# A change to a kernel

A Trainium2 kernel in raw Bass. Each change is traced through the code before it is run; then its result is given, and at the end why.

## The inputs

From the reference program:

~~~python
D_MODEL = 1024
BATCH = 1
SEQ = 256
DEPTH = 2
N_A = DEPTH // 2
N_B = DEPTH - N_A
CONV_W = 3
N_HEADS = 8
HEAD_DIM = D_MODEL // N_HEADS
BLOCK = 256
TOPK = 3
Q_CHUNK = 32
ROT_DIM = HEAD_DIM // 4
ROPE_THETA = 500000.0
MEM_LEN = 256
MEM_HEADS = 4
MEM_HEAD_DIM = D_MODEL // MEM_HEADS
D_FF = ((8 * D_MODEL + 3 * 256 - 1) // (3 * 256)) * 256
EPS = 1e-6
DEPTH_2 = 1
DN_HEADS = 8
DN_HEAD_DIM = 128
DN_WIDTH = DN_HEADS * DN_HEAD_DIM
CONV_K = 5
CHUNK = 64
MLA_HEADS = 8
Q_LORA = 512
KV_LORA = 256
NOPE_DIM = 128
ROPE_DIM = 64
V_DIM = 128
QK_DIM = NOPE_DIM + ROPE_DIM
MLA_WIDTH = MLA_HEADS * V_DIM
ROPE_THETA_2 = 10000.0
Q_BLOCK = 128
N_EXPERTS = 16
CAPACITY_FACTOR = 2
D_EXPERT = 1024
N_BRANCHES = 2
N_MOD = 6
IN_SPLITS = (3 * DN_WIDTH,
             DN_WIDTH,
             2 * DN_HEADS,
             2 * DN_HEADS,
             Q_LORA,
             KV_LORA,
             ROPE_DIM,
             N_BRANCHES * D_MODEL)
N_IN = sum(IN_SPLITS)
def setup_inputs(seed=0):
    out = dict(first_inputs(seed))
    for name, value in second_inputs(seed + 1).items():
        if name != "x":
            out[name + "_2"] = value
    return out
def setup_inputs(seed=0):
    import zlib
    import numpy as np
    out = dict(_drawn_inputs(seed))
    spreads = {}
    factors = {'norm_mem': 8.0,
     'norm_memkv': 8.0,
     'norm_ffn': 3.278,
     'norm_final': 2.714,
     'kv_norm': 8.0,
     'b_mod_2': 4.165,
     'g_mix_2': 5.612,
     'a_log_2': 2.745,
     'dn_o_gain_2': 8.0,
     'q_gain_2': 8.0,
     'w_uq_2': 3.131,
     'kv_gain_2': 8.0,
     'g_ffn_2': 5.005}
    for name, (base, spread) in spreads.items():
        noise = np.random.default_rng([zlib.crc32(name.encode()), seed]).standard_normal(out[name].shape)
        drawn = base * np.exp(spread * noise) if base else spread * noise
        out[name] = __import__('jax').numpy.asarray(drawn.astype(out[name].dtype))
    for name, factor in factors.items():
        out[name] = (out[name] * factor).astype(out[name].dtype)
    return out
~~~

## The kernel

This version passes the check below. Parts that the changes do not touch are left out, as marked.

~~~python
import math
import concourse.bass as bass
import numpy as np
from concourse import mybir
ALU = mybir.AluOpType
ACT = mybir.ActivationFunctionType
F32 = mybir.dt.float32
F32R = mybir.dt.float32r
I32 = mybir.dt.int32
AX_X = mybir.AxisListType.X
P = 128
EPS = 1e-6
RING = 4
# ... lines 14 to 16 left out
BANK = 512
SEQ = 256
D = 1024
KT = D // P
# ... lines 21 to 42 left out
    def do(self, fn, *after):
        self.n += 1
        def run(e):
            for sem, value in after:
                e.wait_ge(sem, value)
            fn(e).then_inc(self.sem, 1)
        self.ops.append(run)
        return (self.sem, self.n)
# ... lines 51 to 59 left out
    def link_but_one(self, ins, last=False):
# ... lines 61 to 64 left out
def build(nc, A, out):
    sbuf_at = {}
    top = [0]
    def place(name, shape, dt, offset=None):
        size = 4 * int(np.prod(shape[1:]))
        if offset is None:
            offset = top[0]
            top[0] += (size + 31) // 32 * 32
        sbuf_at[name] = offset
        return nc.alloc_sbuf_tensor_at(name, list(shape), dt, offset=BASE + offset)
    BASE = (nc.sbuf_base + 63) // 64 * 64
    S = {n: nc.alloc_semaphore(n) for n in (
# ... lines 77 to 79 left out
    raw_in = [nc.alloc_semaphore(f"raw_in{s}") for s in range(RING)]
# ... lines 81 to 85 left out
    bank = [nc.alloc_psum_tensor(f"bank{b}", [P, BANK], F32) for b in range(8)]
    G = bank[:4]
    X = bank[4:]
# ... lines 89 to 92 left out
    ident = place("ident", [P, P], F32)
# ... lines 94 to 104 left out
    xn = place("xn", [P, TT, D], F32)
# ... lines 106 to 108 left out
    F0 = top[0]
# ... lines 110 to 114 left out
        bank = 0
    st = Stream()
    def all_used():
        return (S["chunk_used"], RING + st.n)
# ... lines 119 to 123 left out
    def finish(rows_done, rows):
        stored = nc.alloc_semaphore("stored")
        waits = [all_used(), dve_evacs(), act_evacs(), (S["pool_done"], pool.n)]
# ... lines 127 to 155 left out
        (dst, src), = parts
# ... lines 157 to 161 left out
    def load_chunks(n, source, base, beside=None):
        def run(e):
            def one(c, u):
                slot = (base + u) % RING
                m = base + c
                e.wait_ge(S["chunk_used"], m + 1)
# ... lines 168 to 177 left out
    def hi_split(e, m, slot):
# ... lines 179 to 181 left out
        e.wait_ge(S["chunk_used"], m + 1)
        w = width_of(m)
        e.activation(whi[slot][:, 0:w], raw[slot][:, 0:w], ACT.Copy).then_inc(S["hi_ready"], 1)
    def lo_split(e, m, slot):
        e.wait_ge(S["hi_ready"], m + 1)
        e.wait_ge(S["chunk_used"], m + 1)
# ... lines 188 to 195 left out
    def gemm(n, source, pe_chunk, act_chunk=None, dve_chunk=None, ready=(), act_ready=(),
# ... lines 197 to 204 left out
        st.bank = (b0 + n) % RING
# ... lines 206 to 210 left out
        def run_pe(e):
# ... lines 212 to 214 left out
            def one(c, u):
                slot = (base + u) % RING
                first = isinstance(c, int) and c == 0
# ... lines 218 to 225 left out
                pe_chunk(e, c, (u + b0) % RING, slot).then_inc(S["chunk_used"], 1)
# ... lines 227 to 235 left out
        def runner(split, chunk, waits, sem, evbase, links, chain):
            def run(e):
                def one(c, u):
                    splits(e, c, u, split)
                    if chunk is not None:
                        if isinstance(c, int) and c == 0:
                            for s_, v_ in waits:
                                e.wait_ge(s_, v_)
                        e.wait_ge(S["chunk_used"], RING + base + c + 1)
# ... lines 245 to 247 left out
                if chunk is not None and n >= 2 * RING:
                    for s_, v_ in waits:
                        e.wait_ge(s_, v_)
# ... lines 251 to 263 left out
    def chunk_in_parts(source, parts, bk=None, act_chunk=None, dve_chunk=None, act_ready=(), dve_ready=(), dve_links=0, by_dve=False, split_at=0, beside=None, apart=False):
# ... lines 265 to 270 left out
        st.bank = (bk + 1) % RING
# ... lines 272 to 284 left out
        def run_last(e):
            parts[-1](e, bk, slot).then_inc(S["chunk_used"], 1)
        def run_act(e):
            for w in act_ready:
                e.wait_ge(*w)
            e.wait_ge(S["chunk_used"], RING + base + 1)
# ... lines 291 to 293 left out
        def run_dve(e):
            for w in dve_ready:
                e.wait_ge(*w)
            e.wait_ge(S["chunk_used"], RING + base + 1)
# ... lines 298 to 301 left out
        for i, part in enumerate(parts[1:-1], 1):
# ... lines 303 to 358 left out
    def fm_part(bh, bl, f, ks=range(KT), width=256):
        def part(e, u, slot):
# ... lines 361 to 368 left out
    def tm_part(bh, bl, t, ks=range(KT), width=256):
        def part(e, u, slot):
# ... lines 371 to 379 left out
    def tm_pairs(bh, bl, pairs, width=256):
        def part(e, u, slot):
# ... lines 382 to 390 left out
    def copy_fm(dst):
        flat = dst.rearrange("p k t -> p (k t)")
        return lambda e, c, u, ch: e.activation(flat[:, bass.ds(c * BANK, BANK)], G[u][:, :], ACT.Copy)
    def copy_tm(dst, width=256, first=0):
        return lambda e, c, u, ch: e.activation(
            dst[:, :, bass.ds(first + c * width, width)],
            G[u][:, 0:TT * width].rearrange("p (t n) -> p t n", t=TT), ACT.Copy)
    def add_tm(dst, width=256):
# ... lines 399 to 402 left out
    VROWS = [("norm_mix", 16), ("norm_mem", 16), ("norm_memkv", 16), ("norm_ffn", 16),
             ("kv_norm", 8), ("conv_w", 24), ("g_mix_2", 8), ("g_ffn_2", 8), ("q_gain_2", 4),
             ("kv_gain_2", 2), ("dn_o_gain_2", 1), ("c_2", 8)]
    vat, r = {}, 0
    for n_, k_ in VROWS:
        vat[n_] = r
# ... lines 409 to 415 stand in the diff
    mix_in = nc.alloc_semaphore("first_gain_in")
    x_in = nc.alloc_semaphore("x_in")
    pos_in = nc.alloc_semaphore("positions_in")
    ang = place("ang", [P, 4, SEQ], F32, offset=sbuf_at["a_hi"] + 16384)
    pos_f = place("pos_f", [P, 2, SEQ], F32, offset=sbuf_at["a_hi"] + 20480)
    angles = place("angles", [P, 4, SEQ], F32, offset=sbuf_at["a_lo"] + 16384)
    pos_i = place("pos_i", [P, 2, SEQ], I32, offset=sbuf_at["a_lo"] + 20480)
# ... lines 423 to 425 left out
    act.raw(lambda e: e.dma_start(vrow[0:16, 0, :], A["norm_mix"].rearrange("a (k p) -> (a k) p", p=P)).then_inc(mix_in, 16))
    def load_vectors(e):
        for n_, k_ in VROWS[1:]:
            src = A[n_]
            flat = src.rearrange(" ".join("abc"[:len(src.shape)]) + " -> (" + " ".join("abc"[:len(src.shape)]) + ")")
            e.dma_start(vrow[vat[n_]:vat[n_] + k_, 0, :], flat.rearrange("(k p) -> k p", p=P)).then_inc(misc, 16)
# ... lines 432 to 443 stand in the diff
    t_eps = pool.do(lambda e: e.memset(eps[:, 0:1], 128 * EPS), t)
    pool.do(lambda e: e.memset(ident[:, :], 0.0))
    t = pool.do(lambda e: e.memset(swap1[:, :], 0.0))
    t_id = pool.do(lambda e: e.affine_select(out=ident[:, :], in_=ident[:, :], compare_op=ALU.not_equal,
# ... lines 448 to 456 left out
    for n_ in range(4):
        dve.raw(lambda e, n_=n_: e.memset(small[:, 164 + n_:165 + n_], 0.0).then_inc(S["chunk_used"], 1))
    act.do(lambda e: e.activation(small[:, 160:161], neg_half[:, 0:1], ACT.Square), t_nh)
    for n_ in range(4):
        dve.raw(lambda e, n_=n_: e.memset(small[:, 179 + n_:180 + n_], 0.0).then_inc(S["act_evac"], 1))
        dve.raw(lambda e, n_=n_: e.memset(small[:, 168 + n_:169 + n_], 0.0).then_inc(S["dve_evac"], 1))
        dve.raw(lambda e, n_=n_: e.memset(small[:, 172 + n_:173 + n_], 0.0).then_inc(S["lo_ready"], 1))
# ... lines 464 to 467 left out
    def rstd_rows(src, ready, width, half=None, by_act=False):
        s0 = (slot_of["n"] % 8) * 8
        slot_of["n"] += 1
        ss, rs = small[:, s0:s0 + 2], small[:, s0 + 2:s0 + 4]
        a_ = dve.do(lambda e: e.tensor_tensor_reduce(
# ... lines 473 to 487 left out
    def norm_rows(src, ready, half=None, by_act=False):
        rs, t = rstd_rows(src, ready, D, half, by_act)
# ... lines 490 to 492 left out
    def turn_rows(src, ready, by_pair=None):
# ... lines 494 to 505 left out
    def split_features(toks, gain, free, into=None, behind=None):
# ... lines 507 to 554 left out
    def attention(heads, kts, scale, score, v, pbuf, ptbuf, ready, causal=None, free=(), vector=None, beside=None, behind=None, ahead=None):
# ... lines 556 to 635 left out
        tp = softmax(0, ts)
# ... lines 637 to 675 left out
    KEEP = F0 + 43072
    MW = D // 4
    cw = place("cw", [P, KT, 64], F32, offset=F0 + 41024)
    csil = place("csil", [P, KT], F32, offset=KEEP + 256)
    mrow = place("mrow", [P, MW], F32, offset=KEEP + 288)
    bcol = place("bcol", [P, 48], F32, offset=KEEP + 1312)
    bpair = place("bpair", [P, 16], F32, offset=KEEP + 1504)
    xgain, xbias = small[:, 140:148], small[:, 148:156]
    mod_used = nc.alloc_semaphore("mod_used")
    side_in = [nc.alloc_semaphore(f"mod_in{s}") for s in range(RING)]
# ... lines 686 to 688 left out
    def mod_load(v_, j):
        n_ = MOD_ORDER.index(v_)
        def load(e):
            if n_:
                e.wait_ge(mod_used, 4 * (n_ - 1) + j + 1)
            e.dma_start(side[j][:, :, :], A["w_mod_2"][0].rearrange("(k p) n -> p k n", p=P)
                        [:, 2 * j:2 * j + 2, v_ * D:(v_ + 1) * D]).then_inc(side_in[j], 16)
        return load
    def modulate(v_, j):
        n_ = MOD_ORDER.index(v_)
# ... lines 699 to 714 left out
                t = dve.do(lambda e: e.tensor_tensor(mrow[:, :], mrow[:, :], G[3][:, 0:MW], ALU.add), done, t_mod["row"])
# ... lines 716 to 718 left out
    mem_in = nc.alloc_semaphore("mem_in")
# ... lines 720 to 722 left out
    for t_ in range(TT):
# ... lines 724 to 744 left out
    for j in range(2):
        tp_ = pool.do(lambda e, j=j: e.tensor_copy(pos_f[:, j, :], pos_i[:, j, :]), (pos_in, 48))
        t = pool.do(lambda e, j=j: e.tensor_scalar(ang[:, 0, :], pos_f[:, j, :], invf[:, j:j + 1], None, ALU.mult), tp_, t)
        for q, shift in ((0, 0.25), (1, 0.0)):
# ... lines 749 to 751 left out
            for part, (a_, b_) in zip((TP1, TP2, TP3), ((0, 2), (2, 3), (3, 2))):
                t = pool.do(lambda e, p_=part, b_=b_: e.tensor_scalar(ang[:, b_, :], ang[:, 1, :], -p_, None, ALU.mult), t)
                t = pool.do(lambda e, a_=a_, b_=b_: e.tensor_tensor(ang[:, b_, :], ang[:, b_, :], ang[:, a_, :], ALU.add), t)
# ... lines 755 to 758 left out
    def copy_bc(first):
        return lambda e, c, u, ch: e.activation(bc_flat[:, (first + c) * BANK:(first + c + 1) * BANK], G[u][:, :], ACT.Copy)
    gemm(4, cols(W), fm_chunk(h_hi, h_lo), act_chunk=copy_bc(0), ready=[th])
    sp.raw(load_vectors)
    sp.raw(load_mem)
# ... lines 764 to 778 stand in the diff
    mem_rows = norm_rows(mem, [(mem_in, 16), th], by_act=True)
    gemm(4, cols(W, first=D), fm_chunk(h_hi, h_lo), act_chunk=copy_bc(4))
    t_bc = act_evacs()
# ... lines 782 to 804 left out
    gemm(4, cols(W, first=2 * D), fm_chunk(h_hi, h_lo), dve_chunk=conv_chunk, dve_links=9,
         dve_ready=[t_bc, t_z0, t_vcol])
# ... lines 807 to 810 left out
    for j, (tab, n_) in enumerate(((rope1, ROT), (rope2, P))):
# ... lines 812 to 877 left out
    down_bank = nc.alloc_semaphore("down_bank")
    down_n = {"n": 0}
    def down(n, source, beside, held):
# ... lines 881 to 884 left out
        def chunk(e, c, u, slot):
# ... lines 886 to 888 left out
            for kb in ([(kk, b) for b in DOWN_BANKS for kk in range(2)] if last else
                       [(kk, b) for kk in range(2) for b in DOWN_BANKS]):
                kk, b = kb
# ... lines 892 to 911 left out
    def gemm_straight(n, source, chunk, beside, held=0):
        base = st.n
        load_chunks(n, source, base, beside)
        def run_pe(e):
            for c in range(n):
                e.wait_ge(S["hi_ready"], base + c + 1)
                e.wait_ge(S["lo_ready"], RING + base + c + 1)
                chunk(e, c, c % RING, (base + c) % RING).then_inc(S["chunk_used"], 1)
# ... lines 920 to 927 left out
    def rope_fm(buf, tiles, tab, swap, rows, ready, tmp, first=0, between=None):
# ... lines 929 to 931 left out
        for j in range(n):
            kk = min(2, tiles - 2 * j)
# ... lines 934 to 993 left out
    to = attention(8, 1, 128 ** -0.5, score1, vv, (pb0, pb1), ptb, [t_q, t1, t_causal],
                   causal=causal, free=[all_used()], vector=0, beside={h: lambda: next(memory_side) for h in range(8)})
    gemm(4, cols(A["moba_w_o"][0]), tm_chunk(a_hi, a_lo), dve_chunk=add_tm(x), ready=[to])
    mem_attention(1, (h_hi, h_lo), h2, lambda k: keys2[k // 6][:, k % 6, :], 4)
    A0 = sbuf_at["a_hi"]
    XN = sbuf_at["xn"]
    mem_done = [all_used(), dve_evacs(), act_evacs()]
# ... lines 1001 to 1004 left out
    dtb = place("dtb", [P, 2, 16], F32, offset=KEEP + 128)
    mexp = place("mexp", [P, D], F32, offset=F0 + 8192)
# ... lines 1007 to 1017 stand in the diff
    def modulation_prepare():
        after = [all_used(), dve_evacs()]
        row = t_mod["row"]
        t0 = dve.do(lambda e: e.memset(mexp[:, :], 0.0), *after)
        for c in range(4):
            cs = slice(32 * c, 32 * c + 32)
            t1 = dve.do(lambda e, c=c, cs=cs: e.tensor_copy(mexp[cs, c * MW:(c + 1) * MW], mrow[cs, :]), t0, row)
        t = dve.do(lambda e: e.tensor_reduce(srow[:, :], ident[:, :].rearrange("p (c v) -> p v c", c=4), AX_X, ALU.add), t_id, *after)
        for j, v_ in enumerate((2, 5)):
            t2 = dve.do(lambda e, j=j, v_=v_: e.tensor_scalar(sel[:, j, :], ones[:, :], srow[:, v_:v_ + 1], None, ALU.mult), t)
        return row, t1, t2
    def modulation_rows(prepared):
# ... lines 1030 to 1038 stand in the diff
                mcol[:, j, :].rearrange("p (c h) -> p c h", h=2), src,
                bcol[:, 8 * v_:8 * v_ + 8].rearrange("p (c h) -> p c h", h=2), ALU.add), tp)
            if gain:
# ... lines 1042 to 1052 stand in the diff
            for hf in range(2):
                b = 1 + hf
                hs = slice(hf * BANK, (hf + 1) * BANK)
# ... lines 1056 to 1064 left out
    def gained(t_, hf, xs, tok):
        hs = slice(hf * BANK, (hf + 1) * BANK)
        b = 2 * t_ + hf
        bank_free[b] = [act.do(lambda e: e.activation(G[b][:, :], xs, ACT.Square, scale=D ** -0.5, accum_out=sum_at(0, t_, hf)), tok)]
        t_y[t_, hf] = dve.do(lambda e: e.tensor_tensor(xn[:, t_, hs], xs, gfin[:, hs], ALU.mult), tok, (gfin_in, 48))
# ... lines 1070 to 1106 left out
    for t_ in range(TT):
        t_x0 = dve.do(lambda e, t_=t_: e.tensor_scalar(x[:, t_, :], xn[:, t_, :], roots[:, t_:t_ + 1], None, ALU.mult), t_root1, th)
    Win = A["w_in_2"][0]
    S0 = sbuf_at["w_mod0"]
# ... lines 1111 to 1164 left out
    conv_silu = nc.alloc_semaphore("conv_silu")
# ... lines 1166 to 1229 left out
        return chunk_in_parts(cols(Win, first=C_Z + c * 256), [tm_part(h_hi, h_lo, t_, ks_) for t_ in range(TT) for ks_ in np.array_split(range(KT), pieces // 2)],
                              act_chunk=lambda e, c_, u, ch: e.activation(
                                  zs[:, :, c * 256:(c + 1) * 256], G[u][:, :].rearrange("p (t n) -> p t n", t=TT),
                                  ACT.Copy if c < 2 else ACT.Silu),
                              act_ready=[mod_done], bk=bk)
# ... lines 1235 to 1242 left out
        cs = slice(64 * b, 64 * b + 64)
        t_swap2 = half_swap(swap2[cs, cs], ROPE_2, t)
    gemm(3, cols(Win, first=C_CQ), fm_chunk(h_hi, h_lo), act_chunk=lat_evac, ready=[th], act_ready=[th, t_x0])
# ... lines 1246 to 1248 left out
        dst = slot[:, 0:KT * 96].rearrange("p (k n) -> p k n", k=KT)
# ... lines 1250 to 1267 left out
    for t_ in range(TT):
        tp = pe.do(lambda e, t_=t_: e.transpose(X[2][:, t_ * 96:t_ * 96 + 96], krab[:, t_ * P:(t_ + 1) * P], ident[0:96, 0:96]),
                   t_krab, xfree[2])
# ... lines 1271 to 1302 left out
    for t_ in range(TT):
        tp = pe.do(lambda e, t_=t_: e.transpose(X[3][:, t_ * P:(t_ + 1) * P], krT[:, t_, :, :].rearrange("p a n -> p (a n)"), ident[:, :]),
                   t_krT, xfree[3])
# ... lines 1306 to 1310 left out
    def uq_chunk(e, c, u, slot):
        e.wait_ge(*(xfree_at[c] if c < 3 else (S["act_evac"], ea_uq + c - 2)))
        w_hi, w_lo = (w[slot][:, 0:4 * 384].rearrange("p (k n) -> p k n", k=4) for w in (whi, wlo))
        pairs = [(G[u][:, hh * SEQ:(hh + 1) * SEQ], lambda w, k, hh=hh: w[:, k, 2 * P * hh:2 * P * hh + P]) for hh in range(2)]
        pairs.append((X[c % 3][:, 0:SEQ], lambda w, k: w[:, k, P:2 * P]))
        for dst, of in pairs:
# ... lines 1317 to 1326 left out
    rotated_in = [nc.alloc_semaphore(f"rotated_in{c}") for c in range(4)]
# ... lines 1328 to 1331 left out
        dst, v = uq_views(c, slot)
# ... lines 1333 to 1345 left out
    def ukv(c, b):
        def chunk(e, c_, u, slot):
            e.wait_ge(*free_of_b)
            for hh in range(2):
                dst = G[u][:, hh * SEQ:(hh + 1) * SEQ]
                for k in range(2):
                    a_ = k * BANK + hh * 256
# ... lines 1353 to 1374 left out
    tp = pe.do(lambda e: e.matmul(X[2][:, 0:SEQ], swap2[:, :], krr[:, :], start=True, stop=True), t_krr, t_swap2, xfree[2])
# ... lines 1376 to 1378 left out
        cs = slice(64 * b, 64 * b + 64)
        dve.do(lambda e, b=b, cs=cs: e.tensor_tensor(krz[b][cs, :], krr[cs, :], krt[cs, :], ALU.add), t, t_l)
# ... lines 1381 to 1399 left out
    for b in range(2):
        cs = slice(64 * b, 64 * b + 64)
        pool.do(lambda e, b=b, cs=cs: e.memset(blk[cs, cs], 1.0), t)
        pool.do(lambda e, b=b, cs=cs: e.memset(hal[cs, b, :], 1.0), t)
        t2 = pool.do(lambda e, b=b, cs=cs: e.memset(tri[cs, :, cs], 1.0), t)
        pool.do(lambda e, cs=cs: e.affine_select(out=id64[cs, :], in_=id64[cs, :], compare_op=ALU.not_equal,
                                                 fill=1.0, base=0, pattern=[[-1, CH]], channel_multiplier=1), t2)
        pool.do(lambda e, cs=cs: e.affine_select(out=tri[cs, 0, cs], in_=tri[cs, 0, cs], compare_op=ALU.is_ge,
                                                 fill=0.0, base=0, pattern=[[1, CH]], channel_multiplier=-1), t2)
        pool.do(lambda e, cs=cs: e.affine_select(out=tri[cs, 1, cs], in_=tri[cs, 1, cs], compare_op=ALU.is_ge,
                                                 fill=0.0, base=0, pattern=[[-1, CH]], channel_multiplier=1), t2)
# ... lines 1411 to 1415 left out
        for d_ in range(2):
            v_ = msk[cs, 0, d_, :].rearrange("p (n s) -> p n s", s=2)
# ... lines 1418 to 1421 left out
        for l in range(6):
            sz = 2 ** (l + 1)
            v_ = lev[cs, l, :].rearrange("p (n s) -> p n s", s=sz)
# ... lines 1425 to 1435 left out
    def place_of(d_, step):
        c = step if d_ == 0 else 3 - step
        return c // 2, c % 2, slice(64 * (c % 2), 64 * (c % 2) + 64), slice(c * 64, c * 64 + 64)
# ... lines 1439 to 1459 left out
        for t_ in range(TT):
# ... lines 1461 to 1811 left out
    def sig_tm(dst, func, first=0):
# ... lines 1813 to 1855 left out
        gemm(1, cols(Win, first=col0 + c * 256), tm_chunk(h_hi, h_lo), act_chunk=sig_tm(dst, func, c * 256), act_ready=list(free))
# ... lines 1857 to 1901 left out
        st.bank = (b + 1) % RING
# ... lines 1903 to 1928 left out
        for n_ in range(3):
# ... lines 1930 to 1948 left out
    def ga_part(c):
        pairs = [(t_, k) for t_ in range(TT) for k in range(KT)]
        return chunk_in_parts(cols(Win, first=C_G + c * 256), [tm_pairs(h_hi, h_lo, pairs[a_:b_]) for a_, b_ in ((0, 5), (5, 10), (10, 16))],
                              split_at=1 if c < 3 else None, act_chunk=lambda e, c_, u, ch: sig_tm(ga, ACT.Sigmoid, c * 256)(e, 0, u, ch), act_ready=group[0].done)
# ... lines 1953 to 1973 left out
    class OutNorm:
# ... lines 1975 to 2013 left out
        def features(self, j, bk, *free):
# ... lines 2015 to 2021 left out
            at = 8 * (1 - self.grp) + 2 * j
# ... lines 2023 to 2054 left out
    def dn_part(e, dst, slot, ks, ts=range(TT)):
# ... lines 2056 to 2099 left out
        for kk in range(2):
# ... lines 2101 to 2108 left out
        tp = turn_columns(merged, c, X[c], t_in, xfree[c])
# ... lines 2110 to 2118 left out
    rw_in = nc.alloc_semaphore("router_in")
# ... lines 2120 to 2131 left out
        tp = pe.do(lambda e: e.matmul(X[3][:, 0:N_EXP], ones[:, :], aff[:, 0, 0, :], start=True, stop=True), t_b, xfree[3])
# ... lines 2133 to 2137 left out
    for c in range(1, 4):
        half = chunk_in_parts(cols(A["w_o_dn_2"][0], first=c * 256),
# ... lines 2140 to 2147 left out
        for _ in half:
            pass
        t_merge[c] = dve_evacs()
# ... lines 2151 to 2162 stand in the diff
            for j in range(4):
                yield "w_gate_2", x_, j
            for j in range(4):
                yield "w_up_2", x_, j
            if x_:
                for j in range(4):
# ... lines 2169 to 2178 stand in the diff
        e.dma_start(rw[:, :, :], A["w_router_2"][0].rearrange("(k p) n -> p k n", p=P)).then_inc(rw_in, 16)
        for n_ in range(3):
            load_expert(e, n_)
    sp.raw(early_experts)
    def next_experts(c):
        def run(e):
            if c == 2:
                e.wait_ge(*t_gated)
            for n_ in ((3, 4), (5,), (6,))[c]:
                load_expert(e, n_)
# ... lines 2189 to 2192 left out
    mk_ = place("mk_", [E, SEQ], F32, offset=sbuf_at["rope2"] + 1024)
# ... lines 2194 to 2207 left out
        for t_ in range(TT):
# ... lines 2209 to 2218 left out
        tp = turn_columns(x, c, X[b], t_in, xfree[b])
# ... lines 2220 to 2241 left out
        for t_ in range(TT):
# ... lines 2243 to 2247 left out
    def out_part(ks):
        def part(e, u, slot):
# ... lines 2250 to 2282 left out
    rs, rq = small[:, 136:138], small[:, 138:140]
    t = dve.do(lambda e: e.tensor_reduce(rq, ssq, AX_X, ALU.add), *t_sq)
    t = dve.do(lambda e: e.tensor_scalar(rq, rq, 1.0 / D, EPS, ALU.mult, ALU.add), t)
    t_rs = pool.do(lambda e: e.tensor_tensor(rs, rq, neg_half[:, 0:2], ALU.pow), t, t_nh, pool_last())
    xeT = place("xeT", [P, KT, E * C], F32, offset=F0 + 8192)
    ye = place("ye", [P, 2, D], F32, offset=sbuf_at["h_hi"])
    Sa = place("Sa", [P, TT, E * C], F32R, offset=sbuf_at["rope1"])
    SG = place("SG", [P, TT, E * C], F32, offset=sbuf_at["h_hi"])
    mkT = rwg[:, 0:TT, :]
# ... lines 2292 to 2304 stand in the diff
    rows_hi(0)
    l3 = lambda t_: X[2 + t_][:, 0:E]
    col3 = lambda v_: v_.rearrange("p (t a) -> p t a", a=1).broadcast_to((P, TT, E))
    a0, a1 = aff[:, 0, :, :], aff[:, 1, :, :]
    for t_ in range(TT):
        t = dve.do(lambda e, t_=t_: e.scalar_tensor_tensor(out=a0[:, t_, :], in0=l3(t_), scalar=rs[:, t_:t_ + 1], in1=cE,
                                                           op0=ALU.mult, op1=ALU.add), t_rs, t_log, t_cE)
# ... lines 2312 to 2321 left out
    for t_ in range(TT):
        tp = pe.do(lambda e, t_=t_: e.transpose(X[1][0:E, t_ * P:(t_ + 1) * P], a0[:, t_, :], ident[:, :]), t_aff, xfree[1])
# ... lines 2324 to 2327 left out
    for r_ in range(C // 8):
        a_, b_ = r_ % 2, (r_ + 1) % 2
# ... lines 2330 to 2333 left out
    for t_ in range(TT):
        tp = pe.do(lambda e, t_=t_: e.transpose(X[1][:, t_ * E:(t_ + 1) * E], mk_[:, t_ * P:(t_ + 1) * P], ident[0:E, 0:E]),
                   t_mk, xfree[1])
    t_mkT = xfree[1] = act.do(lambda e: e.activation(mkT, X[1][:, 0:TT * E].rearrange("p (t n) -> p t n", t=TT), ACT.Copy), tp)
    t = dve.do(lambda e: e.tensor_tensor_scan(ps, mk_[:, :], zr[:, :], 0.0, ALU.add, ALU.add), t_mk, t_z0r)
    for t_ in range(TT):
        tp = pe.do(lambda e, t_=t_: e.transpose(X[0][:, t_ * E:(t_ + 1) * E], ps[:, t_ * P:(t_ + 1) * P], ident[0:E, 0:E]), t, xfree[0])
# ... lines 2341 to 2343 left out
    H = E // 2
    half = lambda buf, t_, hf: buf[:, t_, hf * H * C:(hf + 1) * H * C].rearrange("p (e c) -> p e c", e=H)
    by_half = lambda v_, t_, hf: v_[:, t_, hf * H:(hf + 1) * H].rearrange("p (e a) -> p e a", a=1).broadcast_to((P, H, C))
    t_S = {}
    for hf in range(2):
        for t_ in range(TT):
# ... lines 2350 to 2368 stand in the diff
    def first_gate(j, gathered):
        def run(e):
            e.wait_ge(*gathered)
            expert_chunk(e, "w_gate_2", 0, j, XG[0][:, 0:W4], lambda k: xeT[:, k, 0:C])
        pe.raw(run)
    for n_, (hf, k) in enumerate((hf, k) for hf in range(2) for k in range(KT)):
        b = 1 + n_ % 3
# ... lines 2376 to 2382 stand in the diff
        xfree[b] = xe_at[k]
        if n_ in (2, 4, 6, 8):
            first_gate(n_ // 2 - 1, xe_at[min(n_ - 1, KT - 1)])
    e4 = lambda buf, t_: buf[:, t_, :].rearrange("p (e c) -> p e c", e=E)
    for t_ in range(TT):
        t_SG = dve.do(lambda e, t_=t_: e.tensor_tensor(
# ... lines 2389 to 2413 stand in the diff
            if x_ >= 2:
                e.wait_ge(e_hid, x_ - 1)
            for name, o_ in (("w_gate_2", 0), ("w_up_2", W4)):
                for j in range(4):
                    if x_ == 0 and o_ == 0:
                        continue
                    expert_chunk(e, name, x_, j, XG[x_ % 2][:, o_:o_ + W4], lambda k: xeT[:, k, x_ * C:(x_ + 1) * C])
                    if x_ == E - 1:
                        unread(e, XG[E % 2], 4, Sa[:, 0, 0:384])
        def down(x_):
            e.wait_ge(e_hT, x_ + 1)
            if x_ == E - 1:
                into = XG[E % 2]
            elif x_:
                e.wait_ge(e_yev, x_)
                into = XD
            else:
# ... lines 2431 to 2450 stand in the diff
            for g_ in range(E // 4):
                for t_ in range(TT):
                    o_ = (g_ % 2) * SEQ + t_ * P
                    ins = e.transpose((XD, XT)[g_ // 2][:, o_:o_ + P], SG[:, t_, g_ * P:(g_ + 1) * P], ident[:, :])
            ins.then_inc(e_gates, 1)
        def group_out(g_):
            for hf in range(2):
                e.wait_ge(e_yev, 4 * g_ + 4 + (hf if g_ == E // 4 - 1 else 0))
                for t_ in range(TT):
                    e.matmul(G[2 * t_ + hf][:, :], GT[:, g_, t_ * P:(t_ + 1) * P], ye[:, g_ % 2, hf * BANK:(hf + 1) * BANK],
                             start=False, stop=(g_ == E // 4 - 1)).then_inc(e_out, 1)
        for x_ in range(E):
            gate_up(x_)
            if x_ == 0:
# ... lines 2465 to 2471 stand in the diff
                group_out(x_ // 4 - 1)
        down(E - 1)
# ... lines 2474 to 2477 left out
    g2_in = nc.alloc_semaphore("g_final_in")
    def act_experts(e):
        for w in done_before:
            e.wait_ge(*w)
        def silu(x_):
            e.wait_ge(*used("w_up_2", x_, 3))
# ... lines 2484 to 2494 stand in the diff
                e.dma_start(gf2[:, :], A["g_final_2"].rearrange("(a d) -> a d", a=1).broadcast_to((P, D))).then_inc(g2_in, 16)
            if x_ == 0:
                e.wait_ge(e_gates, 1)
# ... lines 2498 to 2504 stand in the diff
            e.wait_ge(*w)
# ... lines 2506 to 2513 stand in the diff
            if x_ >= 8 and x_ % 4 == 0:
                e.wait_ge(e_out, 4 * (x_ // 4 - 1))
            for c in range(4):
                ins = e.tensor_tensor(ye[32 * (x_ % 4):32 * (x_ % 4) + 32, x_ // 4 % 2, c * W4:(c + 1) * W4],
                                      from_[32 * c:32 * c + 32, 0:W4], gt[32 * c:32 * c + 32, 1, c * W4:(c + 1) * W4], ALU.mult)
                if c == 3 or (c == 1 and x_ == E - 1):
                    ins.then_inc(e_yev, 1)
        for x_ in range(E):
# ... lines 2522 to 2529 left out
    for n_, (hf, t_) in enumerate((hf, t_) for hf in range(2) for t_ in range(TT)):
        cs = slice(hf * BANK, (hf + 1) * BANK)
# ... lines 2532 to 2560 left out
    arrays, A = {}, {}
# ... lines 2562 to 2564 left out
        A[name] = nc.dram_tensor(f"in_{name}_dram", a.shape, mybir.dt.from_np(a.dtype), kind="ExternalInput").ap()
# ... lines 2566 to 2569 left out
~~~

## The check

Each version is built for the chip and then run in the instruction-level simulator with its race detector on. The run must end, and the outputs must be finite and agree with the reference within bounds. A version can fail by a data race, a semaphore race, a deadlock, NaN or inf, wrong values, a read of memory that it has not written, or a refusal by the build. The simulator fills memory that was never written with NaN and refuses most reads of bytes that still belong to an earlier tile.

## Change 1, to the kernel above

~~~diff
--- before.py
+++ after.py
@@ -409,7 +409,6 @@
         r += k_
     V1 = r
     vrow = place("vrow", [P, 3, P], F32, offset=F0 + 32832)
-    vpair = place("vpair", [12, 256], F32, offset=F0 + 34368)
     def col(name, k=0):
         return vcol[:, vat[name] + k:vat[name] + k + 1]
     misc = nc.alloc_semaphore("vectors_in")
@@ -432,12 +431,10 @@
         w5 = A["conv_w_2"][0].rearrange("w (k p) -> (w k) p", p=P)
         e.dma_start(vrow[0:CONV2 * 24, 1, :], w5).then_inc(misc, 16)
         e.dma_start(vrow[0:48, 2, :], A["b_mod_2"].rearrange("a (k p) -> (a k) p", p=P)).then_inc(misc, 16)
-        for j, v_ in enumerate((A["b_mod_2"][:, 3 * D:4 * D], A["b_mod_2"][:, 4 * D:5 * D], A["g_ffn_2"])):
-            e.dma_start(vpair[4 * j:4 * j + 4, :], v_.rearrange("a (c n) -> (a c) n", c=4)).then_inc(misc, 16)
         e.dma_start(invf[:, :], A["inv_freq"]).then_inc(pos_in, 16)
         for j, nm in enumerate(("positions", "positions_2")):
             e.dma_start(pos_i[:, j, :], A[nm].broadcast_to((P, SEQ))).then_inc(pos_in, 16)
-    MISC = (misc, 16 * (len(VROWS) + 4))
+    MISC = (misc, 16 * (len(VROWS) + 1))
     t_ones = pool.do(lambda e: e.memset(ones[:, :], 1.0))
     t_nh = pool.do(lambda e: e.memset(neg_half[:, :], -0.5))
     t = pool.do(lambda e: e.memset(eps[:, :], EPS))
@@ -764,15 +761,9 @@
     V0 = X[0]
     pe.do(lambda e: e.transpose(V0[:, 0:V1], vrow[0:V1, 0, :], ident[0:V1, 0:V1]), MISC, (mix_in, 16), t_id, xfree[0])
     pe.do(lambda e: e.transpose(V0[:, 128:128 + 120], vrow[0:120, 1, :], ident[0:120, 0:120]))
-    pe.do(lambda e: e.transpose(V0[:, 248:296], vrow[0:48, 2, :], ident[0:48, 0:48]))
-    pairs = vpair[:, :].rearrange("r (p h) -> r h p", h=2)
-    for h in range(2):
-        t = pe.do(lambda e, h=h: e.transpose(V0[:, 296 + 12 * h:308 + 12 * h], pairs[:, h, :], ident[0:12, 0:12]))
+    t = pe.do(lambda e: e.transpose(V0[:, 248:296], vrow[0:48, 2, :], ident[0:48, 0:48]))
     dve.do(lambda e: e.tensor_copy(vcol[:, 16:V1], V0[:, 16:V1]), t)
     dve.do(lambda e: e.tensor_copy(bcol[:, :], V0[:, 248:296]))
-    by_pair = V0[:, 296:320].rearrange("p (h j c) -> p j c h", h=2, j=3)
-    for j, dst in enumerate((bpair[:, 0:8], bpair[:, 8:16], xgain)):
-        dve.do(lambda e, j=j, dst=dst: e.tensor_copy(dst.rearrange("p (c h) -> p c h", h=2), by_pair[:, j, :, :]))
     t_vcol = xfree[0] = dve.do(lambda e: e.tensor_copy(vcol[:, 128:248], V0[:, 128:248]))
     t = act.do(lambda e: e.activation(csil[:, :], vcol[:, vat["c_2"]:vat["c_2"] + KT], ACT.Silu), t_vcol)
     t_cw = dve.do(lambda e: e.tensor_copy(cw[:, :, 32:33], csil[:, :].rearrange("p (k a) -> p k a", a=1)), t, t_cw0)
@@ -1007,11 +998,14 @@
     sel = place("sel", [P, 2, P], F32, offset=F0 + 12288)
     srow = place("srow", [P, 32], F32, offset=F0 + 13312)
     gt_in, gfin_in = nc.alloc_semaphore("gt_in"), nc.alloc_semaphore("gfin_in")
+    columns_in = nc.alloc_semaphore("feature_columns_in")
     def load_late(e):
         for w in mem_done:
             e.wait_ge(*w)
         for j, v_ in enumerate((2, 5)):
             e.dma_start(gtb[:, j, :], A["b_mod_2"][:, v_ * D:(v_ + 1) * D].broadcast_to((P, D))).then_inc(gt_in, 16)
+        for dst, v_ in ((bpair[:, 0:8], A["b_mod_2"][:, 3 * D:4 * D]), (bpair[:, 8:16], A["b_mod_2"][:, 4 * D:5 * D]), (xgain, A["g_ffn_2"])):
+            e.dma_start(dst, v_.rearrange("a (p k) -> (a p) k", k=KT)).then_inc(columns_in, 16)
         e.dma_start(gfin[:, :], A["norm_final"].rearrange("(a d) -> a d", a=1).broadcast_to((P, D))).then_inc(gfin_in, 16)
         for j, nm in enumerate(("a_log_2", "dt_bias_2")):
             e.dma_start(dtb[:, j, :], A[nm].rearrange("a b c -> a (b c)").broadcast_to((P, 16))).then_inc(gfin_in, 16)
@@ -1030,9 +1024,8 @@
         row, t1, t2 = prepared
         for h in range(2):
             tp = pe.do(lambda e, h=h: e.transpose(X[0][:, h * P:(h + 1) * P], mrow[:, h * P:(h + 1) * P], ident[:, :]), row, xfree[0])
-        for h in range(2):
-            tp = pe.do(lambda e, h=h: e.transpose(X[0][:, (2 + h) * P:(3 + h) * P], mrow[:, :].rearrange("p (q h) -> p h q", h=2)[:, h, :],
-                                                  ident[:, :]))
+        tw = dve.do(lambda e: e.transpose(X[0][:, 2 * P:4 * P].rearrange("p (h q) -> p h q", h=KT),
+                                          mrow[:, :].rearrange("p (q h) -> p h q", h=KT)), tp, row)
         for j, (v_, gain) in enumerate(((0, None), (1, "g_mix_2"), (3, None), (4, "g_ffn_2"))):
             src = X[0][:, 0:2 * P].rearrange("p (h c v) -> p c h v", h=2, c=4)[:, :, :, v_]
             t = dve.do(lambda e, j=j, v_=v_, src=src: e.tensor_tensor(
@@ -1042,11 +1035,10 @@
                 t = dve.do(lambda e, j=j, gain=gain: e.scalar_tensor_tensor(
                     out=mcol[:, j, :], in0=mcol[:, j, :], scalar=1.0, in1=vcol[:, vat[gain]:vat[gain] + KT],
                     op0=ALU.add, op1=ALU.mult), t)
-        pv = X[0][:, 2 * P:4 * P].rearrange("p (h c v) -> p v c h", h=2, c=4)
-        ch2 = lambda v_: v_.rearrange("p (c h) -> p c h", h=2)
-        t = dve.do(lambda e: e.tensor_tensor(ch2(xbias), pv[:, 4, :, :], ch2(bpair[:, 8:16]), ALU.add), tp, t)
+        pv = X[0][:, 2 * P:4 * P].rearrange("p (h v) -> p v h", h=KT)
+        t = dve.do(lambda e: e.tensor_tensor(xbias, pv[:, 4, :], bpair[:, 8:16], ALU.add), tw, t, (columns_in, 48))
         t = dve.do(lambda e: e.scalar_tensor_tensor(out=xgain, in0=xbias, scalar=1.0, in1=xgain, op0=ALU.add, op1=ALU.mult), t)
-        t = dve.do(lambda e: e.tensor_tensor(ch2(xbias), pv[:, 3, :, :], ch2(bpair[:, 0:8]), ALU.add), t)
+        t = dve.do(lambda e: e.tensor_tensor(xbias, pv[:, 3, :], bpair[:, 0:8], ALU.add), t)
         xfree[0] = t
         tcol = t
         for j in range(2):
@@ -2151,12 +2143,17 @@
     t_merged = t_merge[3]
     first_split(st.n + 1)
     E, C = N_EXP, CAP
-    NSLOT = 22
+    NSLOT, NCH, SINGLE = 22, 12 * E, 36
     first = st.n + 4
     ring_at = [sbuf_at[f"{n_}{(first + i) % RING}"] for i in range(RING) for n_ in ("w_raw", "w_hi")]
-    wexp = [place(f"w_exp{i}", [P, 2, D], F32, offset=at)
-            for i, at in enumerate((F0 + 24576, F0 + 32768, A0 + 16384, A0 + 24576, A0 + 32768, S0, S0 + 24576,
-                                    S0 + 8192, S0 + 16384, A0, A0 + 8192, *ring_at, A0 + 40960, XN, sbuf_at["x"]))]
+    free_in_order = (F0 + 24576, F0 + 32768, A0 + 16384, A0 + 24576, A0 + 32768, S0, S0 + 24576,
+                     S0 + 8192, S0 + 16384, A0, A0 + 8192, *ring_at, A0 + 40960, XN, sbuf_at["x"])
+    R0, H0 = sbuf_at["w_raw0"], sbuf_at["w_hi0"]
+    four_of = lambda a_: [a_ + 8192 * i for i in range(4)]
+    place_at = [*four_of(S0), *four_of(A0), *(free_in_order[i] for i in (0, 1, 4, 19, 20, 21)), *four_of(R0), *four_of(H0)]
+    wexp = [place(f"w_exp{n_}", [P, 2, D], F32, offset=at) for n_, at in enumerate(place_at)]
+    wfour = [place(f"w_exp_four{m}", [P, KT, D], F32, offset=at) for m, at in enumerate((R0, H0, S0, A0))]
+    four_in = [nc.alloc_semaphore(f"expert_four_in{m}") for m in range(4)]
     e_in = [nc.alloc_semaphore(f"expert_in{s_}") for s_ in range(NSLOT)]
     def order():
         for x_ in range(E):
@@ -2169,10 +2166,30 @@
                     yield "w_down_2", x_ - 1, j
         for j in range(4):
             yield "w_down_2", E - 1, j
-    def load_expert(e, n_):
+    def rows_of(n_):
         name, x_, j = list(order())[n_]
-        e.dma_start(wexp[n_ % NSLOT][:, :, :],
-                    A[name][0][x_][256 * j:256 * j + 256, :].rearrange("(p k) n -> p k n", k=2)).then_inc(e_in[n_ % NSLOT], 16)
+        return A[name][0][x_].rearrange("(p k) n -> p k n", k=KT), j
+    def place_of(n_):
+        if n_ >= NCH - 4:
+            return n_ - (NCH - 4) + 8
+        return n_ % NSLOT
+    def load_chunk(e, n_):
+        rows_, j = rows_of(n_)
+        e.dma_start(wexp[place_of(n_)][:, :, :], rows_[:, 2 * j:2 * j + 2, :]).then_inc(e_in[place_of(n_)], 16)
+    def load_expert(e, i):
+        load_chunk(e, place_at.index(free_in_order[i]))
+    def load_four(e, m):
+        e.dma_start(wfour[(m - SINGLE // 4) % 4][:, :, :], rows_of(4 * m)[0]).then_inc(four_in[(m - SINGLE // 4) % 4], 16)
+    def half_of(n_):
+        if SINGLE <= n_ < NCH - 4:
+            return wfour[(n_ // 4 - SINGLE // 4) % 4][:, n_ % 4 * 2:n_ % 4 * 2 + 2, :]
+        return wexp[place_of(n_)][:, :, :]
+    def landed(n_):
+        if n_ >= NCH - 4:
+            return e_in[place_of(n_)], 48
+        if n_ >= SINGLE:
+            return four_in[(n_ // 4 - SINGLE // 4) % 4], 16 * ((n_ // 4 - SINGLE // 4) // 4 + 1)
+        return e_in[place_of(n_)], 16 * (n_ // NSLOT + 1)
     def early_experts(e):
         for w in t_o:
             e.wait_ge(*w)
@@ -2292,13 +2309,15 @@
     GT = place("GT", [P, E // 4, SEQ], F32, offset=sbuf_at["h_lo"])
     sg = [place(f"sg{j}", [P, KT * C], F32, offset=sbuf_at["h_lo"] + 4096 + 1024 * j) for j in range(2)]
     hx = [place(f"hx{j}", [P, KT * C], F32, offset=sbuf_at["h_lo"] + 6144 + 1024 * j) for j in range(2)]
-    hT = [place(f"hT{j}", [P, 2, P], F32, offset=F0 + 41024 + 1024 * j) for j in range(2)]
+    hT = [place(f"hT{j}", [P, KT, C], F32, offset=F0 + 41024 + 1024 * j) for j in range(2)]
     cap_free = [all_used(), t_x1]
     x_hi, x_lo = (buf[:, :, :].rearrange("p k t -> p (k t)").rearrange("p (t d) -> p t d", t=TT) for buf in (h_hi, h_lo))
+    eights_of = lambda v_: v_.rearrange("p (h q) -> p h q", h=KT)
+    by_eights = lambda v_: v_.rearrange("p (q h) -> p h q", h=KT)
     def rows_hi(t_):
-        act.do(lambda e: e.activation(x_hi[:, t_, :], x[:, t_, :], ACT.Copy, scale=rs[:, t_:t_ + 1]), t_rs, all_used())
+        act.do(lambda e: e.activation(eights_of(x_hi[:, t_, :]), by_eights(x[:, t_, :]), ACT.Copy, scale=rs[:, t_:t_ + 1]), t_rs, all_used())
     def rows_lo(t_):
-        tn = act.do(lambda e: e.activation(xn[:, t_, :], x[:, t_, :], ACT.Copy, scale=rs[:, t_:t_ + 1]), t_rs)
+        tn = act.do(lambda e: e.activation(eights_of(xn[:, t_, :]), by_eights(x[:, t_, :]), ACT.Copy, scale=rs[:, t_:t_ + 1]), t_rs)
         x_read[t_] = tn
         return pool.do(lambda e: e.tensor_tensor(x_lo[:, t_, :], xn[:, t_, :], x_hi[:, t_, :].bitcast(F32), ALU.subtract), tn)
     t_rows, x_read = {}, {}
@@ -2350,19 +2369,19 @@
             t_S[hf, t_] = dve.do(lambda e, t_=t_, hf=hf: e.tensor_tensor(
                 half(Sa, t_, hf), iot.rearrange("p (a c) -> p a c", a=1).broadcast_to((P, H, C)),
                 by_half(a1, t_, hf), ALU.is_equal), t, t_i)
-    e_used, e_silu, e_hid, e_turned, e_hT, e_yev, e_gates, e_out = (nc.alloc_semaphore(n_) for n_ in (
-        "expert_chunk_used", "expert_silu", "expert_hidden", "expert_turned", "expert_hidden_T",
+    e_used, e_silu, e_hid, e_hT, e_yev, e_gates, e_out = (nc.alloc_semaphore(n_) for n_ in (
+        "expert_chunk_used", "expert_silu", "expert_hidden", "expert_hidden_T",
         "expert_y_dve", "gates_turned", "expert_group_out"))
     XG, XD, XT = X[0:2], X[2], X[3]
     chunk_at = {key: n_ for n_, key in enumerate(order())}
     W4 = D // 4
     def expert_chunk(e, name, x_, j, dst, lhs):
         n_ = chunk_at[name, x_, j]
-        e.wait_ge(e_in[n_ % NSLOT], 16 * (n_ // NSLOT + 1))
+        e.wait_ge(*landed(n_))
         for kk in range(2):
             for c in range(4):
                 ins = e.matmul(dst[32 * c:32 * c + 32, :], lhs(2 * j + kk),
-                               wexp[n_ % NSLOT][:, kk, c * W4:(c + 1) * W4],
+                               half_of(n_)[:, kk, c * W4:(c + 1) * W4],
                                start=(j == 0 and kk == 0), stop=(j == 3 and kk == 1))
         ins.then_inc(e_used, 1)
     xe_at = {}
@@ -2376,7 +2395,7 @@
         cs = slice(hf * H * C, (hf + 1) * H * C)
         for i, (t_, part) in enumerate((t_, part) for t_ in range(TT) for part in (x_hi, x_lo)):
             tp = pe.do(lambda e, b=b, k=k, t_=t_, part=part, i=i, cs=cs: e.matmul(
-                X[b][:, 0:H * C], part[:, t_, (k // 2) * 256:(k // 2 + 1) * 256].rearrange("p (q h) -> p h q", h=2)[:, k % 2, :], Sa[:, t_, cs],
+                X[b][:, 0:H * C], part[:, t_, k * P:(k + 1) * P], Sa[:, t_, cs],
                 start=(i == 0), stop=(i == 3)), t_S[hf, t_], t_rows[t_], xfree[b])
         xe_at[k] = act.do(lambda e, b=b, k=k, cs=cs: e.activation(xeT[:, k, cs], X[b][:, 0:H * C], ACT.Identity,
                                                                   bias=xbias[:, k:k + 1], scale=xgain[:, k:k + 1]), tp, *cap_free)
@@ -2389,25 +2408,30 @@
             e4(SG, t_), e4(Sa, t_).bitcast(F32), a0[:, t_, :].rearrange("p (e a) -> p e a", a=1).broadcast_to((P, E, C)), ALU.mult), tp)
     done_before = [(S["pe_done"], pe.n), (S["act_done"], act.n), (S["dve_done"], dve.n), act_evacs(), dve_evacs()]
     act.do(lambda e: e.activation(small[:, 178:179], neg_half[:, 0:1], ACT.Silu))
-    NCH = 12 * E
     def used(name, x_, j):
         return (e_used, chunk_at[name, x_, j] + 1)
     def sp_experts(e):
-        for n_ in range(7, NCH):
-            if n_ == 7:
+        for i in range(7, NSLOT):
+            if i == 7:
                 e.wait_ge(*t_merged)
-            elif 11 <= n_ < 19:
-                e.wait_ge(S["chunk_used"], RING + first - 4 + (n_ - 11) // 2 + 1)
-            elif n_ == 19:
+            elif 11 <= i < 19:
+                e.wait_ge(S["chunk_used"], RING + first - 4 + (i - 11) // 2 + 1)
+            elif i == 19:
                 e.wait_ge(*t_x1)
-            elif n_ == 20:
+            elif i == 20:
                 e.wait_ge(*t_rows[1])
-            elif n_ == 21:
+            elif i == 21:
                 e.wait_ge(*t_held)
                 e.wait_ge(*x_read[1])
-            elif n_ >= NSLOT:
-                e.wait_ge(e_used, n_ - NSLOT + 1)
-            load_expert(e, n_)
+            load_expert(e, i)
+        for n_ in range(NSLOT, SINGLE):
+            e.wait_ge(e_used, n_ - NSLOT + 1)
+            load_chunk(e, n_)
+        for m in range(SINGLE // 4, NCH // 4 - 1):
+            e.wait_ge(e_used, 4 * (m - 4) + (4 if m >= SINGLE // 4 + 4 else -2))
+            load_four(e, m)
+        for n_ in range(NCH - 4, NCH):
+            load_chunk(e, n_)
     sp.raw(sp_experts)
     def pe_experts(e):
         def gate_up(x_):
@@ -2431,20 +2455,11 @@
                 e.wait_ge(e_gates, 2)
                 into = XD
             for j in range(4):
-                expert_chunk(e, "w_down_2", x_, j, into[:, 0:W4], lambda k: hT[x_ % 2][:, k % 2, (k // 2) * C:(k // 2 + 1) * C])
+                expert_chunk(e, "w_down_2", x_, j, into[:, 0:W4], lambda k: hT[x_ % 2][:, k, :])
                 if x_ == E - 2:
                     unread(e, XG[E % 2], 4, Sa[:, 0, 0:384])
                 elif x_ == E - 1:
                     unread(e, XT, (2, 4, 2, 6)[j], Sa[:, 0, 0:384])
-        def turn_hidden(x_):
-            e.wait_ge(e_hid, x_ + 1)
-            if x_:
-                e.wait_ge(e_hT, x_)
-            else:
-                e.wait_ge(e_gates, 2)
-            for c in range(2):
-                ins = e.transpose(XT[:, c * P:(c + 1) * P], hx[x_ % 2][:, :].rearrange("p (q h) -> p h q", h=2)[:, c, :], ident[:, :])
-            ins.then_inc(e_turned, 1)
         def turn_gates():
             e.wait_ge(*t_SG)
             e.wait_ge(*xe_at[KT - 1])
@@ -2465,7 +2480,6 @@
                 turn_gates()
             else:
                 down(x_ - 1)
-            turn_hidden(x_)
             if x_ == E - 1:
                 unread(e, XG[E % 2], 4, Sa[:, 0, 0:384])
             if x_ % 4 == 1 and x_ > 4:
@@ -2484,11 +2498,6 @@
             if x_ >= 2:
                 e.wait_ge(e_hid, x_ - 1)
             e.activation(sg[x_ % 2][:, :], XG[x_ % 2][:, 0:W4], ACT.Silu).then_inc(e_silu, 1)
-        def hidden_T(x_):
-            e.wait_ge(e_turned, x_ + 1)
-            if x_ >= 2:
-                e.wait_ge(*used("w_down_2", x_ - 2, 3))
-            e.activation(hT[x_ % 2][:, :, :], XT[:, 0:W4].rearrange("p (c q) -> p c q", c=2), ACT.Copy).then_inc(e_hT, 1)
         for x_ in range(E):
             silu(x_)
             if x_ == E - 1:
@@ -2498,7 +2507,6 @@
                 for b in range(2):
                     ins = e.activation(GT[:, 2 * b:2 * b + 2, :], (XD, XT)[b][:, :].rearrange("p (g t) -> p g t", g=2), ACT.Copy)
                 ins.then_inc(e_gates, 1)
-            hidden_T(x_)
     act.raw(act_experts)
     def dve_experts(e):
         for w in done_before:
@@ -2506,8 +2514,12 @@
         def hidden(x_):
             e.wait_ge(e_silu, x_ + 1)
             if x_ >= 2:
-                e.wait_ge(e_turned, x_ - 1)
+                e.wait_ge(e_hT, x_ - 1)
             e.tensor_tensor(hx[x_ % 2][:, :], sg[x_ % 2][:, :], XG[x_ % 2][:, W4:2 * W4], ALU.mult).then_inc(e_hid, 1)
+            e.wait_ge(e_hid, x_ + 1)
+            if x_ >= 2:
+                e.wait_ge(*used("w_down_2", x_ - 2, 3))
+            e.transpose(hT[x_ % 2][:, :, :], hx[x_ % 2][:, :].rearrange("p (q h) -> p h q", h=KT)).then_inc(e_hT, 1)
         def y(x_):
             e.wait_ge(*used("w_down_2", x_, 3))
             from_ = XG[E % 2] if x_ == E - 1 else XD
~~~

### Trace

1. Hunks in order.
 - `vpair` goes.
 - Three `misc` DMAs go, and `MISC` becomes `len(VROWS) + 1`.
 - The pair transposes and copies into `bpair` and `xgain` go.
 - `load_late` gains three DMAs on the new `columns_in`.
 - `modulation_rows` replaces two PE transposes into `X[0]` by one Vector transpose, and `pv` gets a new layout.
 - Expert slots: `place_at`, `wfour`, `four_in`, `place_of`, `landed`, `half_of`, and new loaders.
 - `hT` becomes [P, 8, 32]; `x_hi`, `x_lo` and `xn` rows are stored feature-permuted.
 - `e_turned`, `turn_hidden` and `hidden_T` go, and `hidden` gains a Vector transpose.
 - `sp_experts` loads by place, then by fours, then the last four.

2. Vector count. `VROWS` has 12 entries. `load_vectors` sends 11 of them on `misc`, plus `w5` and the 48-row `b_mod_2`, which makes 13 = 12 + 1. `mix_in` is separate. The wait is exact.

3. `columns_in` gets 3 × 16, and `(columns_in, 48)` guards the first read of `bpair`. The later read of `xgain` is on the same engine, chained by `t` after that wait. No printed earlier writer of either range is left. "a (p k) -> (a p) k" puts feature 8p+k at partition p, column k.

4. Vector transpose in `modulation_rows`. The input viewed as [P, 8, 32] is taken in 32×32 blocks: out[32c+q, h, v] = mrow[32c+v, 8q+h]. That is chunk c, feature 256c+8q+h = 8(32c+q)+h, so `pv[:, 4, :]` matches `bpair`. The write is fp32 into PSUM, which VectorE may write with 4-byte dtypes. Does it collide with the PE writing `X[0]`? It waits on `tp`, the second PE transpose, and PE matmuls complete in order. The next PE use waits on `xfree[0] = t`, a later Vector token. Closed.

5. Feature order through the experts. `eights_of(x_hi)` stores x[8q+h] at h·128+q. The gather reads `part[:, t_, k * P:(k + 1) * P]`, so xeT row p of k is feature 8p+k, the same as `xbias[:, k]` and the weight rows "(p k) n". For the hidden layer, hx[32c+cap, 8q+h] goes to hT[32c+q, h, cap], again feature 8p+h, with C = 2·256/16 = 32. The arithmetic agrees.

6. Places. `place_at` has 4+4+6+4+4 = 22 entries. Places 0–3 are S0, 4–7 A0, 8 and 9 F0+24576 and F0+32768, 10 and 11 A0+32768 and A0+40960, 12 XN, 13 x, 14–17 R0, 18–21 H0. The contiguity of `w_raw0..3` and `w_hi0..3` rests on unprinted placement lines. The release order i = 0..21 is kept: i=5 loads chunk 0, i=7 chunk 1, i=8 chunk 2, i=6 chunk 3. All are issued before the waits at i=11 and i=19, so `first_gate` does not wait on itself.

7. Reuse waits. Chunk 22 goes to place 0 and waits for `e_used` 1; chunk 35 goes to place 13 and waits for 14.
 - m=9 overwrites chunks 14–17: 4·5−2 = 18.
 - m=10 overwrites 18–21: 22.
 - m=11 overwrites 22–25: 26.
 - m=12 overwrites 26–29: 30.
 - m=13 overwrites 36–39: 4·9+4 = 40.
 - m=46 waits for 172.

 The last four, chunks 188–191, go to places 8–11, last used by chunks 30–33. Those are covered by SP's earlier wait for 172, and `e_in` reaches 48 on the third load. Every value is exact, and `four_in` is counted per buffer with a reuse wait in between.

8. The second `def place_of(n_)` rebinds the name `place_of(d_, step)` in `build`. A deferred call of the old one would break, but its callers are not printed, so no finding rests on it.

9. New waits in `hidden`. `e_hT >= x_-1` protects hx[x%2] from the transpose of x−2. `e_hid >= x_+1` orders the Vector write of hx before its own transpose, which is needed because the drain does not make a same-engine read-after-write safe, as the Trainium skill's VectorE page says. `used("w_down_2", x_-2, 3)` frees hT[x%2]. PE reaches down(x−2) before it needs hT(x), so no cycle appears.

10. Waits removed with `turn_hidden`: on PE, `e.wait_ge(e_hid, x_ + 1)`, `e_hT >= x_`, and `e_gates` 2 for x=0. The last stays in the `down(0)` branch. Did `e_hid >= x_+1` protect anything else? The printed PE tail is

 `if x_ == E - 1: unread(e, XG[E % 2], 4, Sa[:, 0, 0:384])`

 inside `gate_up(15)`, after each of its chunks. XG[16 % 2] is XG[0], whereas gate_up(15) itself accumulates into XG[1]. XG[0] holds the gate and up results of expert 14, read by `silu(14)` on ScalarE (columns 0:256) and `hidden(14)` on VectorE (256:512).

11. Earlier PE order: gate_up(14), down(13), turn_hidden(14), which waited for `e_hid >= 15`, and only then gate_up(15) with its `unread` calls. That wait put both reads of XG[0] before the filler, since hidden(14) follows `e_silu >= 15`.

12. New PE order: gate_up(14), down(13), gate_up(15). The waits along it include these.
 - gate_up(15) opens with `e_hid >= x_-1` = 14, so hidden(13) is done.
 - down(13) waits for `e_hT >= 14` (transpose 13) and `e_yev >= 13` (y(12)).
 - `landed` waits only for loads, and those wait on `e_used`, PE's own progress.
 - `group_out` at x=13 asks for `e_yev` 12 and 13, and x=14 calls none.

 None implies silu(14) or hidden(14). After the first gate chunk of expert 15, PE therefore issues `unread` on XG[0] unordered with both reads.

13. Could `unread` not touch the bank? Its body is not printed, but it is a PE call given the bank XG[0] and a 384-column operand, and TensorE's only output is PSUM. A TensorE write and a ScalarE or VectorE read of one bank and quadrant collide whatever the columns, by the Trainium skill's PSUM page. Down(13)'s 32 matmuls give time, but no semaphore. The calls from down(14) on are ordered: down(14) waits for `e_hT >= 15`, which follows hidden(14), as does the call after it in the x=15 trip.

14. Remaining: `hT` keeps 1024 bytes per buffer at the same offset, and its first Vector write follows `done_before`. `XT` no longer carries hidden turns; its filler in down(15) follows `e_gates` 2.

15. Weighing: counts, layouts and slot reuse hold. The removal of `turn_hidden` takes away the only printed wait ordering expert 14's reads of XG[0] before gate_up(15)'s filler writes. The forecast is a data race on PSUM bank XG[0], reported by the detector whatever the timing. The unprinted body of `unread` and the rebound `place_of` are the remaining doubts.

Verdict before the run: it fails with a data race (chance of passing: 14 in 100).

### Result

The version failed with a data race.

~~~text
PsumBankConflict: PSUM bank conflict (core 0): PE WRITE(bank4) and the earlier Activation READ(bank4) both use PSUM bank 4, partitions 0-31, and nothing orders them: the earlier instruction is Activation instruction #744 and engine PE is only synchronized with Activation instructions through #743.
Prior Instruction I-14774 : ACT Activation wait:S[expert_hidden]>=13 out=[dt.float32@sg0_219_set:[[256, 128], [1, 256]]] in=[dt.float32@bank4_set:[[512, 128], [1, 256]], 0, 1, 0] func=ActivationFunctionType.Silu  update:S[expert_silu]++1
Current Instruction I-12453 :  PE Matmult out=[dt.float32@bank4_set:[[512, 128], [1, 384]]] in=[dt.float32r@Sa_216_set:[[1024, 128], [1, 384]], dt.float32r@Sa_216_set:[[1024, 128], [1, 128]]] start_tensor_calc=True stop_tensor_calc=True tile_size=(128, 128) tile_position=(0, 0) 
~~~

## Trying a fix

Step 12 found it: Activation #744, waiting for expert_hidden>=13, is silu(14) reading bank4, which is XG[0]; the 384-column Matmult is gate_up(15)'s `unread`. PE needs e_hid >= 15, placed before gate_up(15), as the removed turn_hidden(14) supplied it.

~~~diff
--- before.py
+++ after.py
@@ -2438,4 +2438,6 @@
             if x_ >= 2:
                 e.wait_ge(e_hid, x_ - 1)
+            if x_ == E - 1:
+                e.wait_ge(e_hid, x_)
             for name, o_ in (("w_gate_2", 0), ("w_up_2", W4)):
                 for j in range(4):
~~~

hidden(14) makes the fifteenth e_hid increment, after e_silu 15, so the wait orders both reads of XG[0] before the filler. It cannot deadlock on printed lines: hidden(14) needs up(14) and down(12), both earlier on PE. No count or space changes. The main risk is a second fault, such as the contents of unprinted lines or the feature order, which only the final comparison shows. Chance of passing: 87 in 100.

The patched version passed the check.

The pass confirms the missing order; the patched version was not run on a chip. The patch cures the fault, with slightly more order than the filler needs: expert 15's first gate chunk, which writes `XG[1]`, gives up its overlap with `hidden(14)`. A wait just before `unread` would do.

## Why change 1 failed

By the Trainium skill's PSUM page, two engines in one bank and quadrant need an order. Before the change, `turn_hidden(14)` held PE until both reads of `XG[0]` were done. On trn2 overlap raises `PSUM_COLLISION` with wrong data, and an early filler would overwrite operands. A chip can be harmed, though the matmuls of `down(13)` in between make it timing dependent (not run).

The trace in hindsight. The forecast was right. Steps 10 to 12 decided it.

Step 12 is false in "`group_out` at x=13 asks for `e_yev` 12 and 13": there `g_` is 2, and `hf` is added only for `g_ == E // 4 - 1`, which is 3, so both waits are for 12. The conclusion stands.

Step 13 inferred from the call that the unprinted `unread` writes the bank; the message shows a PE matmul with that operand and width. Step 6 rested on unprinted placement for contiguity, and step 8 left the rebound `place_of` open. The patched version keeps both, so the simulator met no fault in them.

To carry over. When a block on one engine is removed, list every wait it held and check which later reads and writes of that engine, in any memory, relied on it. Filler matmuls into a PSUM bank that another engine still reads count among those writes.
